# A change to a kernel

A Trainium2 kernel in raw Bass for eight cores. Each change is traced through the code before it is run; then its result is given, and at the end why.

## The inputs

From the reference program:

~~~python
D_MODEL = 1024
BATCH = 8
SEQ = 4096
DEPTH = 1
MLSTM_HEADS = 4
MLSTM_DIM = D_MODEL
MLSTM_HEAD_DIM = MLSTM_DIM // MLSTM_HEADS
MLSTM_CHUNK = 64
CONV_WIDTH = 3
SGU_DIM = D_MODEL
SGU_GROUPS = 8
SGU_GROUP_DIM = SGU_DIM // SGU_GROUPS
SGU_CHUNK = 128
FF_DIM = 4 * D_MODEL
N_BRANCH = 2
N_GATE_ROWS = 4
F_BIAS_LO = 3.0
F_BIAS_HI = 6.0
EPS = 1e-6
IN_SIZES = (2 * MLSTM_DIM, MLSTM_DIM, MLSTM_DIM, SGU_DIM, SGU_DIM, N_BRANCH * D_MODEL, N_GATE_ROWS * MLSTM_HEADS)
D_IN = 2 * MLSTM_DIM + MLSTM_DIM + MLSTM_DIM + SGU_DIM + SGU_DIM + N_BRANCH * D_MODEL + N_GATE_ROWS * MLSTM_HEADS
kernel_name = 'hybrid_mlstm_sgu_block'
def setup_inputs(seed: int = 0) -> dict:
    key = jax.random.key(seed)
    ks = jax.random.split(key, 20)
    D = D_MODEL
    H = MLSTM_HEADS
    nrm = jax.random.normal
    f32 = jnp.float32
    x = nrm(ks[0], (BATCH, SEQ, D), f32)
    c = nrm(ks[1], (BATCH, D), f32)
    w_ada = nrm(ks[2], (DEPTH, D, 6 * D), f32) * (0.5 * D ** -0.5)
    b_ada = 0.01 * nrm(ks[3], (DEPTH, 6 * D), f32)
    norm1_g = 1.0 + 0.01 * nrm(ks[4], (DEPTH, D), f32)
    norm2_g = 1.0 + 0.01 * nrm(ks[5], (DEPTH, D), f32)
    w_in = nrm(ks[6], (DEPTH, D, D_IN), f32) * D ** -0.5
    f_lin = jnp.linspace(F_BIAS_LO, F_BIAS_HI, H, dtype=f32)
    zeros_h = jnp.zeros((H,), f32)
    b_if = jnp.stack([zeros_h, f_lin, zeros_h, f_lin])[None] + 0.1 * nrm(ks[7], (DEPTH, N_GATE_ROWS, H), f32)
    conv_w = nrm(ks[8], (DEPTH, CONV_WIDTH, 2 * MLSTM_DIM), f32) * CONV_WIDTH ** -0.5
    conv_b = 0.01 * nrm(ks[9], (DEPTH, 2 * MLSTM_DIM), f32)
    mh_g = 1.0 + 0.01 * nrm(ks[10], (DEPTH, MLSTM_DIM), f32)
    ln_v_g = 1.0 + 0.01 * nrm(ks[11], (DEPTH, SGU_DIM), f32)
    ln_v_b = 0.01 * nrm(ks[12], (DEPTH, SGU_DIM), f32)
    w_s = nrm(ks[13], (DEPTH, SGU_GROUPS, SGU_CHUNK, SGU_CHUNK), f32) * SGU_CHUNK ** -0.5
    b_s = 1.0 + 0.1 * nrm(ks[14], (DEPTH, SGU_GROUPS, SGU_CHUNK), f32)
    w_out = nrm(ks[15], (DEPTH, D, D), f32) * D ** -0.5
    w1 = nrm(ks[16], (DEPTH, D, FF_DIM), f32) * D ** -0.5
    w2 = nrm(ks[17], (DEPTH, FF_DIM, D), f32) * FF_DIM ** -0.5
    normf_g = 1.0 + 0.01 * nrm(ks[18], (D,), f32)
    return {'x': x, 'c': c, 'w_ada': w_ada, 'b_ada': b_ada, 'norm1_g': norm1_g, 'norm2_g': norm2_g,
            'w_in': w_in, 'b_if': b_if, 'conv_w': conv_w, 'conv_b': conv_b, 'mh_g': mh_g,
            'ln_v_g': ln_v_g, 'ln_v_b': ln_v_b, 'w_s': w_s, 'b_s': b_s, 'w_out': w_out,
            'w1': w1, 'w2': w2, 'normf_g': normf_g}
~~~

## The kernel

This version passes the check below. Parts that the changes do not touch are left out, as marked.

~~~python
import numpy as np
import ml_dtypes
from contextlib import ExitStack
import concourse.bass as bass
import concourse.mybir as mybir
from concourse.bass_utils import run_bass_kernel_spmd
F32 = mybir.dt.float32
BF16 = mybir.dt.bfloat16
ALU = mybir.AluOpType
AF = mybir.ActivationFunctionType
D = 1024
S = 4096
NT = 32
DIN = 8208
EPS = 1e-6
ARENA_WORDS = 52992
ENGS = ["pe", "act", "dve", "pool", "sp"]
class Res:
    __slots__ = ("name", "lw", "rd")
    def __init__(self, name):
        self.name = name
        self.lw = None
        self.rd = []
class DSem:
    __slots__ = ("handle", "n", "last")
    def __init__(self, handle):
        self.handle = handle
        self.n = 0
        self.last = None
class Op:
    __slots__ = ("eng", "fn", "deps", "gid", "seg", "signal", "dsem", "dval", "count", "occ", "lat",
                 "pos", "fin", "nrem", "succ", "rdy", "waits", "is_bar", "line", "soft", "_excl", "rank")
SYNC_LAT = 0.35
class Sched:
    def __init__(self):
        self.all = []
        self.res = {}
        self.seg = 0
        self.by_rank = set()
        self.lead = 0
    def R(self, *key):
        r = self.res.get(key)
        if r is None:
            r = Res(key)
            self.res[key] = r
        return r
    def op(self, eng, fn, reads=(), writes=(), dsem=None, occ=0.3, lat=None):
        o = Op()
        o.eng = eng
        o.fn = fn
        o.gid = len(self.all)
        o.rank = o.gid - self.lead
        o.seg = self.seg
        o.signal = False
        o.dsem = dsem
        o.dval = 0
        o.count = 0
        o.occ = occ
        o.lat = occ if lat is None else lat
        o.is_bar = False
        import sys as _sys
        f_ = _sys._getframe(1)
        while f_.f_code.co_name != "build_program" and f_.f_back is not None and f_.f_code.co_name not in ("chunk_pair", "prep_part", "p2_proj", "ffn1"):
            f_ = f_.f_back
        o.line = f_.f_lineno
        deps = {}
        soft = set()
        hard = set()
        def add(d, is_soft=False):
            if d is not None and d.seg == o.seg:
                deps[d.gid] = d
                (soft if is_soft else hard).add(d.gid)
        excl = [r for r in reads if r.name[0] == "bank" and r not in writes]
        if excl:
            reads = [r for r in reads if r.name[0] != "bank"]
        for r in reads:
            add(r.lw)
        for w in writes:
            add(w.lw)
            for rr in w.rd:
                add(rr)
        for w in excl:
            lw = w.lw
            if lw is not None:
                add(lw, is_soft=(lw.eng == eng and w in getattr(lw, "_excl", ())))
            for rr in w.rd:
                add(rr)
        o._excl = excl
        writes = list(writes) + excl
        if dsem is not None:
            add(dsem.last, is_soft=True)
            dsem.n += 1
            o.dval = 16 * dsem.n
            dsem.last = o
        o.soft = soft - hard
        o.deps = list(deps.values())
        for r in reads:
            if r.rd and r.rd[-1].seg != o.seg:
                r.rd = []
            r.rd.append(o)
        for w in writes:
            w.lw = o
            w.rd = []
        self.all.append(o)
        return o
    def barrier(self):
        self.seg += 1
    def schedule(self):
        import heapq
        nseg = self.seg + 1
        segs = [[] for _ in range(nseg)]
        for o in self.all:
            segs[o.seg].append(o)
        order = {e: [] for e in ENGS}
        for si, ops in enumerate(segs):
            for o in ops:
                o.succ = []
                o.nrem = len(o.deps)
                o.rdy = 0.0
            for o in ops:
                for d in o.deps:
                    d.succ.append(o)
            urgent = si in self.by_rank
            ready = {e: [] for e in ENGS}
# ... lines 125 to 179 left out
        for e in ENGS:
            seen = {}
            for o in order[e]:
# ... lines 183 to 197 left out
                for key, (val, d) in need.items():
                    seen[key] = val
                    if d.dsem is None:
                        d.signal = True
                    o.waits.append(d)
        for e in ENGS:
            c = 0
# ... lines 205 to 209 left out
def build_program(debug=False, stop_after=99):
    nc = bass.Bass("TRN2", target_bir_lowering=False)
    SCH = Sched()
    R = SCH.R
    def din(name, shape, dt=F32):
        return nc.dram_tensor(name, list(shape), dt, kind="ExternalInput").ap()
    x = din("x", [S, D])
    c_b = din("c_b", [128, 8])
    w_ada = din("w_ada", [D, 6 * D])
    b_ada = din("b_ada", [1, 6 * D])
    n1gb = din("n1gb", [128, D])
    n2gp = din("n2gp", [128, 8])
    w_in = din("w_in", [D, DIN])
    bifb = din("bifb", [128, 512])
    cwp = din("cwp", [128, 48])
    cbp = din("cbp", [128, 16])
    mhgb = din("mhgb", [128, D])
    lngb = din("lngb", [128, D])
    lnbb = din("lnbb", [128, D])
    wsT = din("wsT", [128, 1024])
    bsp = din("bsp", [128, 8])
# ... lines 231 to 234 left out
    cmask = din("cmask", [128, 640])
    identb = din("identb", [128, 128], BF16)
    out = nc.dram_tensor("out", [S, D], F32, kind="ExternalOutput").ap()
    sk = "ExternalOutput" if debug else "Internal"
    mod_d = nc.dram_tensor("mod_d", [6 * D], F32, kind=sk).ap()
    mix_d = nc.dram_tensor("mix_d", [S, D], BF16, kind=sk).ap()
    hf_d = [nc.dram_tensor(f"hf{j}_d", [S, 256], F32, kind=sk).ap() for j in range(2)]
    wq_d = [nc.dram_tensor(f"wq{j}_d", [128, 8, 768], BF16, kind=sk).ap() for j in range(4)]
    wg_d = [nc.dram_tensor(f"wg{j}_d", [128, 8, 512], BF16, kind=sk).ap() for j in range(4)]
    mixa_d = nc.dram_tensor("mixa_d", [S, D], BF16, kind=sk).ap()
    x1_d = nc.dram_tensor("x1_d", [S, D], F32, kind=sk).ap()
    es = ExitStack()
    with es:
        arena = es.enter_context(nc.sbuf_tensor("arena", [128, ARENA_WORDS], F32))
        ps_all = es.enter_context(nc.psum_tensor("ps", [128, 4096], F32))[:, :]
        banks = [ps_all[:, i * 512:(i + 1) * 512] for i in range(8)]
        esem = {e: es.enter_context(nc.semaphore(f"sem_{e}")) for e in ENGS}
        nsem = [0]
        def new_dsem():
            nsem[0] += 1
            return DSem(es.enter_context(nc.semaphore(f"dsem{nsem[0]}")))
        ptr = [0]
        def alloc(shape, dt=F32):
            n = 1
            for s_ in shape[1:]:
                n *= s_
            nb = n * (4 if dt == F32 else 2)
            nb = (nb + 31) // 32 * 32
            off = ptr[0]
            ptr[0] += nb
            assert (ptr[0] <= top[0] or off >= top[0]) and ptr[0] <= ARENA_WORDS * 4, ("arena overflow", ptr[0], top[0])
            ap = arena[:, off // 4:(off + nb) // 4]
            if dt != F32:
                ap = ap.bitcast(dt)
            ap = ap[:, 0:n]
            if len(shape) == 3:
                ap = ap.rearrange("p (a b) -> p a b", a=shape[1], b=shape[2])
            return ap
        top = [ARENA_WORDS * 4]
        def alloc_top(shape, dt=F32):
            n = 1
            for s_ in shape[1:]:
                n *= s_
            nb = (n * (4 if dt == F32 else 2) + 31) // 32 * 32
            top[0] -= nb
            save = ptr[0]
            ptr[0] = top[0]
            ap = alloc(shape, dt)
            ptr[0] = save
            return ap
        def bank_bf(i):
            return banks[i][:, :].bitcast(BF16)
        def PB(i):
            return R("bank", i)
        def nfree(ap):
            n = 1
            for s_ in ap.shape[1:]:
                n *= s_
            return n
        def E(eng, fn, reads=(), writes=(), occ=0.3):
            return SCH.op(eng, fn, reads, writes, occ=occ)
        def DMA(q, o_ap, i_ap, reads, writes, sem, **kw):
            if q == "pool":
                sem = new_dsem()
            nbytes = nfree(o_ap) * o_ap.shape[0] * (4 if o_ap.dtype == F32 else 2)
            return SCH.op(q, lambda e, o_ap=o_ap, i_ap=i_ap, kw=kw: e.dma_start(out=o_ap, in_=i_ap, **kw),
                          reads, writes, dsem=sem, occ=0.4 if q == "sp" else 1.5, lat=3.0 + nbytes / (200e3 if q == 'sp' else 120e3))
        def MMG(items, reads, writes):
            def fn(e, items=items):
                ins = None
                for (o_, l_, r_, st, sp) in items:
                    ins = e.matmul(o_, l_, r_, start=st, stop=sp)
                return ins
            t = 0.0
            for (o_, l_, r_, st, sp) in items:
                t += max(64, nfree(r_)) * 0.000417 * (4 if l_.dtype == F32 else 1) + 0.0025
            return SCH.op("pe", fn, reads, writes, occ=t, lat=t + 0.15)
        def TRG(items, reads, writes):
            def fn(e, items=items):
                ins = None
                for (o_, i_) in items:
                    ins = e.transpose(o_, i_, ident)
                return ins
            t = 0.065 * len(items)
            return SCH.op("pe", fn, reads, writes, occ=t, lat=t + 0.15)
        def ACTF(o_, i_, func, reads, writes, eng="act", **kw):
            t = 0.17 + nfree(o_) * 0.000833 + (0.19 if "accum_out" in kw else 0.0)
            t += 0.093 * sum(not isinstance(kw.get(n_, 1.0), float) for n_ in ("scale", "bias"))
            return SCH.op("act", lambda e, o_=o_, i_=i_, func=func, kw=kw: e.activation(o_, i_, func, **kw),
                          reads, writes, occ=t)
        def vcost(eng, o_):
            if eng == "dve":
                return 0.16 if nfree(o_) < 16 else 0.18 + nfree(o_) * 0.00104
            return 0.15 + nfree(o_) * 0.0022
        def TS(eng, o_, i_, s1, s2, op0, op1, reads, writes):
            t = vcost(eng, o_) if eng == "dve" else 0.2 + nfree(o_) * 0.0012
            if op1 is None:
                return E(eng, lambda e, o_=o_, i_=i_: e.tensor_scalar(o_, i_, s1, None, op0), reads, writes, t)
            return E(eng, lambda e, o_=o_, i_=i_: e.tensor_scalar(o_, i_, s1, s2, op0, op1), reads, writes, t)
        def TT(eng, o_, a_, b_, op, reads, writes):
            return E(eng, lambda e, o_=o_, a_=a_, b_=b_, op=op: e.tensor_tensor(o_, a_, b_, op), reads, writes,
                     0.6 if op == ALU.pow else vcost(eng, o_))
        def STT(o_, a_, sc, b_, op0, op1, reads, writes):
            return E("dve", lambda e, o_=o_, a_=a_, sc=sc, b_=b_, op0=op0, op1=op1:
                     e.scalar_tensor_tensor(o_, a_, sc, b_, op0, op1), reads, writes, vcost("dve", o_))
        def RSTD(ve_ap, out_ap, r_in, r_out):
            return TT("pool", out_ap, ve_ap, neghalf[:, 0:1], ALU.pow, [r_in, RC], [r_out])
        csem = new_dsem()
        RC = R("consts")
        ident = alloc([128, 128], BF16)
        cm = alloc([128, 640])
        maskF = cm[:, 0:128]
        maskB = cm[:, 128:256]
        ones = cm[:, 256:384]
        maskFq = cm[:, 384:512]
        maskBq = cm[:, 512:640]
        neghalf = alloc([128, 8])
        cB = alloc([128, 8])
        bifs = alloc([128, 512])
        cws = alloc([128, 48])
        cbs = alloc([128, 16])
        bss = alloc([128, 8])
        n2gs = alloc([128, 8])
        for (dst, src) in [(ident, identb), (cm, cmask), (cB, c_b), (bifs, bifb), (cws, cwp), (cbs, cbp),
                           (bss, bsp), (n2gs, n2gp)]:
            DMA("sp", dst, src, [], [RC], csem)
        E("pool", lambda e: e.memset(neghalf, -0.5), [], [RC])
        hT = alloc([128, 8, S], BF16)
        base_persist = ptr[0]
        def RH(i):
            return R("hT", i)
        cact = alloc([128, 8])
        csig = alloc([128, 8])
        bada_s = alloc([1, 6 * D])
        NW0 = 4
        rowb = [alloc([1, 512]) for _ in range(NW0)]
        wst = [alloc([128, 8, 512]) for _ in range(NW0)]
        wst_sem = [new_dsem() for _ in range(NW0)]
        row_sem = [new_dsem() for _ in range(NW0)]
        DMA("sp", bada_s[0:1, :], b_ada[0:1, :], [], [RC], csem)
        ACTF(cact, cB, AF.Silu, [RC], [R("cact")])
        RMOD = R("mod_d")
        for nb in range(12):
            b = nb % NW0
            DMA("sp", wst[b], w_ada[:, nb * 512:(nb + 1) * 512].rearrange("(kc p) n -> p kc n", p=128),
                [], [R("wst", b)], wst_sem[b])
            MMG([(banks[b][0:1, 0:512], cact[:, kc:kc + 1], wst[b][:, kc, :], kc == 0, kc == 7) for kc in range(8)],
                [R("cact"), R("wst", b)], [PB(b)])
            TT("dve", rowb[b][0:1, :], banks[b][0:1, 0:512], bada_s[0:1, nb * 512:(nb + 1) * 512], ALU.add,
               [PB(b), RC], [R("rowb", b)])
            DMA("sp", mod_d[nb * 512:(nb + 1) * 512].rearrange("(o n) -> o n", o=1), rowb[b][0:1, :],
                [R("rowb", b)], [RMOD], row_sem[b])
        SCH.barrier()
        ptr[0] = base_persist
        wsgu = alloc([128, 8, 3072], BF16)
        wsgu_sem = new_dsem()
        RW = R("lnc")
        RWs = [R("wsgu", 0), R("wsgu", 1)]
        wss = alloc([128, 8, 128], BF16)
        def p2_weight_loads(after):
            DMA("pool", wsgu[:, :, 0:2048], w_in[:, 4096:6144].rearrange("(kc p) n -> p kc n", p=128), after, [RWs[0]], None)
            DMA("pool", wsgu[:, :, 2048:3072], w_in[:, 7168:8192].rearrange("(kc p) n -> p kc n", p=128), after, [RWs[1]], None)
            DMA("pool", wss, wsT.rearrange("p (g q) -> p g q", g=8), after, [R("wss")], None)
        lgs = alloc([128, D])
        lbs = alloc([128, D])
        DMA("sp", lgs, lngb, [], [RW], wsgu_sem)
        DMA("sp", lbs, lnbb, [], [RW], wsgu_sem)
        base_p2w = ptr[0]
        A1b = alloc([128, D])
        B1b = alloc([128, D])
        tln = alloc([128, D])
        n1s = tln
        p1sem = new_dsem()
        DMA("sp", n1s, n1gb, [], [R("p1c")], p1sem)
        DMA("sp", A1b, mod_d[1024:2048].partition_broadcast(128), [RMOD], [R("p1c")], p1sem)
        DMA("sp", B1b, mod_d[0:1024].partition_broadcast(128), [RMOD], [R("p1c")], p1sem)
        STT(A1b, A1b, 1.0, n1s, ALU.add, ALU.mult, [R("p1c")], [R("A1b")])
        NXB = 2
        xb = [alloc([128, D]) for _ in range(NXB)]
        xsem = [new_dsem() for _ in range(NXB)]
        junk = alloc([128, D], BF16)
        ss = alloc([128, 64])
        t1 = [alloc([128, D])]
        xh = [alloc([128, D], BF16)] * 2
        def phase1_tile(i):
            k3, k2 = i % NXB, i % 2
            DMA("sp", xb[k3], x[i * 128:(i + 1) * 128, :], [], [R("xb", k3)], xsem[k3])
            ACTF(junk, xb[k3], AF.Square, [R("xb", k3)], [R("junk"), R("ss", i)], accum_out=ss[:, i:i + 1])
            TS("dve", ss[:, 32 + i:33 + i], ss[:, i:i + 1], 1.0 / D, EPS, ALU.mult, ALU.add, [R("ss", i)], [R("ve", i)])
            RSTD(ss[:, 32 + i:33 + i], ss[:, i:i + 1], R("ve", i), R("rs", i))
            STT(t1[0], xb[k3], ss[:, i:i + 1], A1b, ALU.mult, ALU.mult, [R("xb", k3), R("rs", i), R("A1b")], [R("t1", 0)])
            TT("dve", xh[k2], t1[0], B1b, ALU.add, [R("t1", 0), R("p1c")], [R("xh", 0)])
            TRG([(bank_bf(7)[:, kc * 128:(kc + 1) * 128], xh[k2][:, kc * 128:(kc + 1) * 128]) for kc in range(8)],
                [R("xh", 0), RC], [PB(7)])
            ACTF(hT[:, :, i * 128:(i + 1) * 128], bank_bf(7).rearrange("p (a b) -> p a b", a=8, b=128), AF.Copy,
                 [PB(7)], [RH(i)])
        wg = alloc_top([128, 8, 16], BF16)
        DMA("pool", wg, w_in[:, 8192:8208].rearrange("(kc p) n -> p kc n", p=128), [], [R("wg")], None)
        precast = []
        for h in range(4):
            for j, c0 in enumerate((0, 1024, 2048)):
                precast.append((wq_d[h][:, :, j * 256:(j + 1) * 256], c0 + h * 256, R("wq_d", h, j)))
        for h in range(4):
            for j, c0 in enumerate((3072, 6144)):
                precast.append((wg_d[h][:, :, j * 256:(j + 1) * 256], c0 + h * 256, R("wg_d", h, j)))
        def cast_weights(i):
            if 8 <= i < 8 + len(precast):
                dst, c0, rr = precast[i - 8]
                DMA("pool", dst, w_in[:, c0:c0 + 256].rearrange("(kc p) n -> p kc n", p=128), [R("ss", i)], [rr], None)
        sg = [alloc([128, D])]
        gu = [alloc([128, D]) for _ in range(2)]
        gv = [alloc([128, D]) for _ in range(2)]
        vn = [alloc([128, D], BF16)] * 2
        yb = alloc([128, D])
        mxb = [alloc([128, D], BF16)] * 2
        mxb_sem = [new_dsem()] * 2
        st2 = alloc([128, 32 * 16])
        def RM(i):
            return R("mix_d", i)
        def p2_proj(i):
            for g in range(6):
                MMG([(banks[g][:, 0:512], hT[:, kc, i * 128:(i + 1) * 128], wsgu[:, kc, g * 512:(g + 1) * 512],
                      kc == 0, kc == 7) for kc in range(8)], [RH(i)] + RWs, [PB(g)])
        phase1_tile(0)
        phase1_tile(1)
        p2_weight_loads([R("ss", 1)])
        p2_proj(0)
        for i in range(NT):
            k = i % 2
            sb = i * 16
            if i + 2 < NT:
                phase1_tile(i + 2)
                cast_weights(i + 2)
            def act_u():
                for hh in range(2):
                    cs = slice(hh * 512, (hh + 1) * 512)
                    ACTF(gu[k][:, cs], banks[hh][:, :], AF.Gelu, [PB(hh)], [R("gu", k, hh)])
            def act_v():
                for hh in range(2):
                    cs = slice(hh * 512, (hh + 1) * 512)
                    ACTF(gv[k][:, cs], banks[2 + hh][:, :], AF.Gelu, [PB(2 + hh)], [R("gv", k, hh)])
                    E("dve", lambda e, o_=st2[:, sb + hh * 6:sb + hh * 6 + 6], i_=gv[k][:, cs]: e.bn_stats(o_, i_),
                      [R("gv", k, hh)], [R("st2", i, hh)])
            def act_m():
                for hh in range(2):
                    cs = slice(hh * 512, (hh + 1) * 512)
                    ACTF(sg[0][:, cs], banks[4 + hh][:, :], AF.Sigmoid, [PB(4 + hh)], [R("sg", 0, hh)])
            if i % 2 == 0:
                act_u(); act_v(); act_m()
            else:
                act_m(); act_v(); act_u()
            if i + 1 < NT:
                p2_proj(i + 1)
            E("dve", lambda e, o_=st2[:, sb + 12:sb + 14], i_=st2[:, sb:sb + 12]: e.bn_aggr(o_, i_),
              [R("st2", i, 0), R("st2", i, 1)], [R("mv", i)])
            TS("dve", st2[:, sb + 14:sb + 15], st2[:, sb + 13:sb + 14], EPS, None, ALU.add, None,
               [R("mv", i)], [R("ve2", i)])
            RSTD(st2[:, sb + 14:sb + 15], st2[:, sb + 15:sb + 16], R("ve2", i), R("rs2", i))
            STT(tln, gv[k], st2[:, sb + 12:sb + 13], lgs, ALU.subtract, ALU.mult,
                [R("gv", k, 0), R("gv", k, 1), R("mv", i), RW], [R("tln")])
            STT(vn[k], tln, st2[:, sb + 15:sb + 16], lbs, ALU.mult, ALU.add, [R("tln"), R("rs2", i), RW], [R("vn", 0)])
            for rnd in range(2):
                bk = 6
                MMG([(banks[bk][:, (g8 % 4) * 128:(g8 % 4 + 1) * 128], wss[:, g8, :], vn[k][:, g8 * 128:(g8 + 1) * 128],
                      True, True) for g8 in range(4 * rnd, 4 * rnd + 4)], [R("vn", 0), R("wss")], [PB(bk)])
                for g8 in range(4 * rnd, 4 * rnd + 4):
                    gs = slice(g8 * 128, (g8 + 1) * 128)
                    STT(yb[:, gs], banks[bk][:, (g8 % 4) * 128:(g8 % 4 + 1) * 128], bss[:, g8:g8 + 1], gu[k][:, gs],
                        ALU.add, ALU.mult, [PB(bk), RC, R("gu", k, g8 // 4)], [R("yb", g8)])
            TT("pool", mxb[k], yb, sg[0], ALU.mult,
               [R("yb", g8) for g8 in range(8)] + [R("sg", 0, 0), R("sg", 0, 1)], [R("mxb", 0)])
            DMA("sp", mix_d[i * 128:(i + 1) * 128, :], mxb[k], [R("mxb", 0)], [RM(i)], mxb_sem[k])
        SCH.barrier()
        ptr[0] = base_persist
        if stop_after <= 2:
            return finish(nc, SCH, esem, None)
        gsc = {nm: alloc([128, 128]) for nm in ["uF", "sF", "uB", "sB"]}
        wvi = alloc([128, 256])
        base_heads = ptr[0]
        G = alloc([128, 32, 16])
        SPf = alloc([128, 128])
        SPb = alloc([128, 128])
        tmpe = alloc([128, 128])
        RG = R("gates")
        for i in range(NT):
            MMG([(banks[0][:, i * 16:(i + 1) * 16], hT[:, kc, i * 128:(i + 1) * 128], wg[:, kc, :], kc == 0, kc == 7)
                 for kc in range(8)], [RH(i), R("wg")], [PB(0)])
        TT("dve", G.rearrange("p a b -> p (a b)"), banks[0][:, :], bifs, ALU.add, [PB(0), RC], [RG])
        for (SPx, c0, key) in [(SPf, 4, "SPf"), (SPb, 12, "SPb")]:
            ACTF(tmpe.rearrange("p (a b) -> p a b", a=32, b=4), G[:, :, c0:c0 + 4], AF.Exp, [RG], [R("tmpe")], scale=-1.0)
            ACTF(SPx, tmpe, AF.Ln, [R("tmpe")], [R(key)], bias=1.0)
        MMG([(banks[1][:, 0:128], maskF, SPf, True, True)], [R("SPf"), RC], [PB(1)])
        MMG([(banks[1][:, 128:256], maskB, SPb, True, True)], [R("SPb"), RC], [PB(1)])
        MMG([(banks[1][:, 256:384], ones, SPf, True, True)], [R("SPf"), RC], [PB(1)])
        MMG([(banks[1][:, 384:512], ones, SPb, True, True)], [R("SPb"), RC], [PB(1)])
        RGS = R("gsc")
        ACTF(gsc["sF"], banks[1][:, 256:384], AF.Exp, [PB(1)], [RGS], scale=-1.0)
        ACTF(gsc["sB"], banks[1][:, 384:512], AF.Exp, [PB(1)], [RGS], scale=-1.0)
        TT("dve", tmpe.rearrange("p (a b) -> p a b", a=32, b=4), banks[1][:, 0:128].rearrange("p (a b) -> p a b", a=32, b=4),
           G[:, :, 0:4], ALU.add, [PB(1), RG, R("SPf"), R("SPb")], [R("tmpe")])
        ACTF(gsc["uF"], tmpe, AF.Exp, [R("tmpe")], [RGS])
        TT("dve", tmpe.rearrange("p (a b) -> p a b", a=32, b=4), banks[1][:, 128:256].rearrange("p (a b) -> p a b", a=32, b=4),
           G[:, :, 8:12], ALU.add, [PB(1), RG, RGS], [R("tmpe")])
        ACTF(gsc["uB"], tmpe, AF.Exp, [R("tmpe")], [RGS])
        for ci, nm in enumerate(["F", "B"]):
# ... lines 540 to 546 left out
        ptr[0] = base_heads
        NS = 10
# ... lines 549 to 573 left out
        NSM = 8
        sml = alloc([128, NSM * 8])
        E("pool", lambda e: e.memset(halo, 0.0), [], [R("halo", c_) for c_ in range(4)])
        def RHF(hh_, i):
            return R("hf_d", hh_ % 2, i)
        def load_qkv(h):
            DMA("sp", wqkv, wq_d[h], [R("wq_d", h, j) for j in range(3)], [R("wqkv")], wqkv_sem)
        def load_og(h):
            DMA("sp", wog, wg_d[h], [R("wg_d", h, j) for j in range(2)], [R("wog")], wog_sem)
            DMA("sp", mhs[h % 2], mhgb[:, h * 256:(h + 1) * 256], [], [R("mhs", h % 2)], mhs_sem[h % 2])
        free_slots = list(range(NS))
        slot_of = {}
        BQ = [0, 1]
        BV, BOG, BN, BD = 2, 3, {"F": 4, "B": 5}, 6
        qctr = [0]
        def conv_w(h, ct):
            return (0 if ct < 2 else 8) + h * 2 + (ct % 2)
# ... lines 591 to 602 left out
        def prep_qk(h, b, ct):
# ... lines 604 to 609 left out
            RA = R("acc", a)
# ... lines 611 to 619 left out
            else:
                ACTF(kTb[b % 2][:, ct - 2, :], ac, AF.Silu, [RA, RC], [R("kT", b % 2, ct - 2)], bias=cbs[:, cti:cti + 1])
        def prep_v(h, b, pr):
            sl = slot_of[(h, b)]
            for j in range(2):
# ... lines 625 to 636 left out
        def prep_s(h, b):
# ... lines 638 to 652 left out
            ACTF(ktS[sl].rearrange("p a b -> p (a b)"), bank_bf(BV), AF.Copy, [PB(BV)], [R("kt", sl)])
        def prep_part(h, b, m):
            if m == 0:
                if b == 0:
# ... lines 657 to 708 left out
        def chunk_pair(hF, iF, hB, iB):
# ... lines 710 to 713 left out
            RSM = R("sml", t % NSM)
            if hF is not None:
                recur("F", hF, iF)
            if hB is not None:
                bsl = slice(iB * 128, (iB + 1) * 128)
                k3 = t % 3
                DMA("sp", hfi[k3], hf_d[hB % 2][bsl, :], [RHF(hB, iB)], [R("hfi", k3)], hfi_sem[k3])
# ... lines 721 to 723 left out
                RT = R("tg", k2)
# ... lines 725 to 749 left out
                DMA("sp", hf_d[hF % 2][fsl, :], hfo[k2], [R("hfo", k2)], [RHF(hF, iF)], hfo_sem[k2])
# ... lines 751 to 759 left out
                DMA("sp", mixa_d[bsl, hB * 256:(hB + 1) * 256], mxo[k2], [R("mxo", k2)], [R("mixa_d", iB, hB)], mxo_sem[k2])
# ... lines 761 to 777 left out
        ptr[0] = 0
        if stop_after <= 3:
            return finish(nc, SCH, esem, None)
        ptr[0] = base_persist - 8 * S * 2
        top[0] = ARENA_WORDS * 4
# ... lines 783 to 787 left out
        RWO = R("wo")
        RWF = R("wf")
# ... lines 790 to 803 left out
        DMA("sp", g1s, mod_d[2048:3072].partition_broadcast(128), [RMOD], [RWO], wosem)
        DMA("sp", g2s, mod_d[5120:6144].partition_broadcast(128), [RMOD], [RWF], wfsem)
        DMA("sp", nfs, nfgb, [], [RWF], wfsem)
        DMA("sp", A2p, mod_d[4096:5120].rearrange("(c p) -> p c", p=128), [RMOD], [RWF], wfsem,
            allow_slow_non_contiguous=True)
        DMA("sp", B2p, mod_d[3072:4096].rearrange("(c p) -> p c", p=128), [RMOD], [RWF], wfsem,
            allow_slow_non_contiguous=True)
# ... lines 811 to 822 left out
        def RX1(i):
            return R("x1_d", i)
# ... lines 825 to 828 left out
            DMA("sp", mxi[k3], mix_d[ts_, :], [RM(i)], [R("mxi", k3)], mxi_sem[k3])
            DMA("sp", xi[k3], x[ts_, :], [], [R("xi", k3)], xi_sem[k3])
            DMA("sp", mai[k3], mixa_d[ts_, :], [R("mixa_d", i, hh_) for hh_ in range(4)], [R("mai", k3)], mai_sem[k3])
# ... lines 832 to 842 left out
            DMA("sp", x1_d[ts_, :], x1o[k], [R("x1o", k)], [RX1(i)], x1o_sem[k])
        SCH.barrier()
        ptr[0] = base_p4
# ... lines 846 to 858 left out
        NG = S // 256
        for g in range(NG):
# ... lines 861 to 865 left out
                DMA("sp", xg[kg][:, s_, :], x1_d[ts_, :], [RX1(i)], [R("xg", kg, s_)], xg_sem[kg][s_])
# ... lines 867 to 877 left out
            rh2 = [R("h2T", kg, 0), R("h2T", kg, 1)]
            def ffn1(ft):
                bk = ft % 3
                MMG([(banks[bk][:, 0:256], w1s[:, kc, ft * 128:(ft + 1) * 128], h2T[kg][:, kc, :], kc == 0, kc == 7)
                     for kc in range(8)], rh2 + RW1, [PB(bk)])
# ... lines 883 to 911 left out
                out_ops.append(DMA("sp", out[ts_, :], tf[s_], [R("tf", s_, 0), R("tf", s_, 1)], [R("out", i)], ob_sem[s_]))
        return finish(nc, SCH, esem, out_ops)
def finish(nc, SCH, esem, out_ops):
    order = SCH.schedule()
    def replay(e, h):
        for o in order[e]:
            for d in o.waits:
                if d.dsem is not None:
                    h.wait_ge(d.dsem.handle, d.dval)
                else:
                    h.wait_ge(esem[d.eng], d.count)
            if o.fn is None:
                if o.signal:
                    h.nop().then_inc(esem[e], 1)
                continue
            ins = o.fn(h)
            if o.dsem is not None:
                ins.then_inc(o.dsem.handle, 16)
            elif o.signal:
                ins.then_inc(esem[e], 1)
    with nc.Block() as block:
        @block.tensor
        def _(h):
            replay("pe", h)
        @block.scalar
        def _(h):
            replay("act", h)
        @block.vector
        def _(h):
            replay("dve", h)
        @block.gpsimd
        def _(h):
            replay("pool", h)
        @block.sync
        def _(h):
            replay("sp", h)
    return nc
def host_inputs(b, x, c, w_ada, b_ada, norm1_g, norm2_g, w_in, b_if, conv_w, conv_b, mh_g,
                ln_v_g, ln_v_b, w_s, b_s, w_out, w1, w2, normf_g):
    f = np.float32
    def bc(v):
        return np.ascontiguousarray(np.broadcast_to(np.asarray(v, f).reshape(1, -1), (128, v.size)))
# ... lines 954 to 956 left out
    cm = np.concatenate([mF, mB, np.ones((128, 128), f), mF / 16.0, mB / 16.0], axis=1)
    cw = np.asarray(conv_w[0], f)
    cwp = np.ascontiguousarray(cw.reshape(3, 16, 128).transpose(2, 1, 0).reshape(128, 48))
    cbp = np.ascontiguousarray(np.asarray(conv_b[0], f).reshape(16, 128).T)
# ... lines 961 to 983 left out
def kernel(**inputs):
    inputs = {k: np.asarray(v) for k, v in inputs.items()}
    nc = build_program()
    in_maps = [host_inputs(b, **inputs) for b in range(8)]
    res = run_bass_kernel_spmd(nc, in_maps, core_ids=list(range(8)))
    return np.stack([np.asarray(r["out"], dtype=np.float32) for r in res.results], axis=0)
~~~

## The check

Each version is built for the chip and then run in the instruction-level simulator with its race detector on. The run must end, and the outputs must be finite and agree with the reference within bounds. A version can fail by a data race, a semaphore race, a deadlock, NaN or inf, wrong values, a read of memory that it has not written, or a refusal by the build. The simulator fills memory that was never written with NaN and refuses most reads of bytes that still belong to an earlier tile.

## Change 1, to the kernel above

~~~diff
--- before.py
+++ after.py
@@ -60,7 +60,7 @@
         o.is_bar = False
         import sys as _sys
         f_ = _sys._getframe(1)
-        while f_.f_code.co_name != "build_program" and f_.f_back is not None and f_.f_code.co_name not in ("chunk_pair", "prep_part", "p2_proj", "ffn1"):
+        while f_.f_code.co_name != "build_program" and f_.f_back is not None and f_.f_code.co_name not in ("chunk_pair", "prep_part", "p2_proj", "p2_gates", "norm1_a", "norm1_b", "norm1_t", "mod_part", "mod_load", "ffn1"):
             f_ = f_.f_back
         o.line = f_.f_lineno
         deps = {}
@@ -103,6 +103,16 @@
             w.rd = []
         self.all.append(o)
         return o
+    def alias(self, old, new):
+        prev = []
+        for key in old:
+            r = self.R(*key)
+            prev += ([r.lw] if r.lw is not None else []) + r.rd
+        prev = list({o.gid: o for o in prev}.values())
+        for key in new:
+            r = self.R(*key)
+            assert r.lw is None and not r.rd, key
+            r.rd = list(prev)
     def barrier(self):
         self.seg += 1
     def schedule(self):
@@ -299,7 +309,7 @@
             nbytes = nfree(o_ap) * o_ap.shape[0] * (4 if o_ap.dtype == F32 else 2)
             return SCH.op(q, lambda e, o_ap=o_ap, i_ap=i_ap, kw=kw: e.dma_start(out=o_ap, in_=i_ap, **kw),
                           reads, writes, dsem=sem, occ=0.4 if q == "sp" else 1.5, lat=3.0 + nbytes / (200e3 if q == 'sp' else 120e3))
-        def MMG(items, reads, writes):
+        def MMG(items, reads, writes, share=1):
             def fn(e, items=items):
                 ins = None
                 for (o_, l_, r_, st, sp) in items:
@@ -308,6 +318,7 @@
             t = 0.0
             for (o_, l_, r_, st, sp) in items:
                 t += max(64, nfree(r_)) * 0.000417 * (4 if l_.dtype == F32 else 1) + 0.0025
+            t /= share
             return SCH.op("pe", fn, reads, writes, occ=t, lat=t + 0.15)
         def TRG(items, reads, writes):
             def fn(e, items=items):
@@ -363,73 +374,111 @@
         base_persist = ptr[0]
         def RH(i):
             return R("hT", i)
-        cact = alloc([128, 8])
-        csig = alloc([128, 8])
-        bada_s = alloc([1, 6 * D])
-        NW0 = 4
-        rowb = [alloc([1, 512]) for _ in range(NW0)]
-        wst = [alloc([128, 8, 512]) for _ in range(NW0)]
-        wst_sem = [new_dsem() for _ in range(NW0)]
-        row_sem = [new_dsem() for _ in range(NW0)]
-        DMA("sp", bada_s[0:1, :], b_ada[0:1, :], [], [RC], csem)
-        ACTF(cact, cB, AF.Silu, [RC], [R("cact")])
+        SCH.by_rank.add(SCH.seg)
         RMOD = R("mod_d")
-        for nb in range(12):
-            b = nb % NW0
-            DMA("sp", wst[b], w_ada[:, nb * 512:(nb + 1) * 512].rearrange("(kc p) n -> p kc n", p=128),
-                [], [R("wst", b)], wst_sem[b])
-            MMG([(banks[b][0:1, 0:512], cact[:, kc:kc + 1], wst[b][:, kc, :], kc == 0, kc == 7) for kc in range(8)],
-                [R("cact"), R("wst", b)], [PB(b)])
-            TT("dve", rowb[b][0:1, :], banks[b][0:1, 0:512], bada_s[0:1, nb * 512:(nb + 1) * 512], ALU.add,
-               [PB(b), RC], [R("rowb", b)])
-            DMA("sp", mod_d[nb * 512:(nb + 1) * 512].rearrange("(o n) -> o n", o=1), rowb[b][0:1, :],
-                [R("rowb", b)], [RMOD], row_sem[b])
-        SCH.barrier()
-        ptr[0] = base_persist
-        wsgu = alloc([128, 8, 3072], BF16)
-        wsgu_sem = new_dsem()
-        RW = R("lnc")
-        RWs = [R("wsgu", 0), R("wsgu", 1)]
+        G = alloc_top([128, 32, 16])
+        wsgu = [alloc([128, 8, 512], BF16) for _ in range(6)]
         wss = alloc([128, 8, 128], BF16)
-        def p2_weight_loads(after):
-            DMA("pool", wsgu[:, :, 0:2048], w_in[:, 4096:6144].rearrange("(kc p) n -> p kc n", p=128), after, [RWs[0]], None)
-            DMA("pool", wsgu[:, :, 2048:3072], w_in[:, 7168:8192].rearrange("(kc p) n -> p kc n", p=128), after, [RWs[1]], None)
-            DMA("pool", wss, wsT.rearrange("p (g q) -> p g q", g=8), after, [R("wss")], None)
         lgs = alloc([128, D])
         lbs = alloc([128, D])
-        DMA("sp", lgs, lngb, [], [RW], wsgu_sem)
-        DMA("sp", lbs, lnbb, [], [RW], wsgu_sem)
-        base_p2w = ptr[0]
         A1b = alloc([128, D])
         B1b = alloc([128, D])
-        tln = alloc([128, D])
-        n1s = tln
-        p1sem = new_dsem()
-        DMA("sp", n1s, n1gb, [], [R("p1c")], p1sem)
-        DMA("sp", A1b, mod_d[1024:2048].partition_broadcast(128), [RMOD], [R("p1c")], p1sem)
-        DMA("sp", B1b, mod_d[0:1024].partition_broadcast(128), [RMOD], [R("p1c")], p1sem)
-        STT(A1b, A1b, 1.0, n1s, ALU.add, ALU.mult, [R("p1c")], [R("A1b")])
-        NXB = 2
+        NXB = 3
         xb = [alloc([128, D]) for _ in range(NXB)]
         xsem = [new_dsem() for _ in range(NXB)]
-        junk = alloc([128, D], BF16)
+        xh = [alloc([128, D], BF16) for _ in range(2)]
         ss = alloc([128, 64])
-        t1 = [alloc([128, D])]
-        xh = [alloc([128, D], BF16)] * 2
-        def phase1_tile(i):
-            k3, k2 = i % NXB, i % 2
-            DMA("sp", xb[k3], x[i * 128:(i + 1) * 128, :], [], [R("xb", k3)], xsem[k3])
-            ACTF(junk, xb[k3], AF.Square, [R("xb", k3)], [R("junk"), R("ss", i)], accum_out=ss[:, i:i + 1])
+        st2 = alloc([128, 4 * 16])
+        wg = alloc([128, 8, 16], BF16)
+        cact = alloc([128, 8])
+        bada = alloc([128, 512])
+        row = alloc([128, 512])
+        wst = alloc([128, 8, 512])
+        base_mod = ptr[0]
+        bsem = new_dsem()
+        msem = new_dsem()
+        wasem = [new_dsem() for _ in range(8)]
+        wst2 = wst.rearrange("p a b -> p (a b)")
+        wad = [wsgu[4 + j].bitcast(F32).rearrange("p a b -> p (a b)") for j in range(2)]
+        wad += [wst2[:, 0:2048], wst2[:, 2048:4096]] + [alloc([128, 2048]) for _ in range(4)]
+        n1s = lgs
+        for j in range(4):
+            DMA("sp", bada[32 * j:32 * j + 1, :], b_ada[0:1, j * 512:(j + 1) * 512], [], [R("bada")], bsem)
+        ACTF(cact, cB, AF.Silu, [RC], [R("cact")])
+        def load_x(i):
+            DMA("sp", xb[i % NXB], x[i * 128:(i + 1) * 128, :], [], [R("xb", i % NXB)], xsem[i % NXB])
+        for kc in range(8):
+            DMA("sp", wad[kc], w_ada[kc * 128:(kc + 1) * 128, 0:2048], [], [R("wad", kc)], wasem[kc])
+            if kc == 1:
+                load_x(0)
+                DMA("sp", n1s, n1gb, [], [R("lgs")], msem)
+        load_x(1)
+        def p2_weight_loads():
+            for n, g in enumerate((2, 3, 0, 1, 4, 5)):
+                c0 = 4096 + g * 512 if g < 4 else 7168 + (g - 4) * 512
+                DMA("pool", wsgu[g], w_in[:, c0:c0 + 512].rearrange("(kc p) n -> p kc n", p=128),
+                    [R("wad", 4)] if n == 0 else [], [R("wsgu", g)], None)
+                if n == 2:
+                    DMA("pool", wss, wsT.rearrange("p (g q) -> p g q", g=8), [], [R("wss")], None)
+                    DMA("pool", wg, w_in[:, 8192:8208].rearrange("(kc p) n -> p kc n", p=128), [], [R("wg")], None)
+        for kc in range(8):
+            MMG([(banks[0][32 * j:32 * j + 1, 0:512], cact[:, kc:kc + 1], wad[kc][:, j * 512:(j + 1) * 512], kc == 0, kc == 7)
+                 for j in range(4)], [R("cact"), R("wad", kc)], [PB(0)], share=3)
+            if kc == 4:
+                for j in range(2):
+                    SCH.alias([("wad", j)], [("wsgu", 4 + j)])
+                p2_weight_loads()
+        lnsem = new_dsem()
+        for j in range(4):
+            pr = slice(32 * j, 32 * j + 1)
+            TT("dve", row[pr, :], banks[0][pr, :], bada[pr, :], ALU.add, [PB(0), R("bada")], [R("row", j)])
+            MMG([(banks[1 + j][:, 0:512], ones[pr, 0:128], row[pr, :], True, True)], [R("row", j), RC], [PB(1 + j)])
+        for j in range(2):
+            cs = slice(j * 512, (j + 1) * 512)
+            ACTF(B1b[:, cs], banks[1 + j][:, :], AF.Copy, [PB(1 + j)], [R("B1b")])
+            STT(A1b[:, cs], banks[3 + j][:, :], 1.0, n1s[:, cs], ALU.add, ALU.mult, [PB(3 + j), R("lgs")], [R("A1b")])
+        DMA("sp", lgs, lngb, [R("B1b"), R("A1b")], [R("lgs")], lnsem)
+        DMA("sp", lbs, lnbb, [], [R("lbs")], new_dsem())
+        def norm1_a(i):
+            k3 = i % NXB
+            ACTF(xh[i % 2], xb[k3], AF.Square, [R("xb", k3)], [R("xh", i % 2), R("ss", i)], accum_out=ss[:, i:i + 1])
             TS("dve", ss[:, 32 + i:33 + i], ss[:, i:i + 1], 1.0 / D, EPS, ALU.mult, ALU.add, [R("ss", i)], [R("ve", i)])
             RSTD(ss[:, 32 + i:33 + i], ss[:, i:i + 1], R("ve", i), R("rs", i))
-            STT(t1[0], xb[k3], ss[:, i:i + 1], A1b, ALU.mult, ALU.mult, [R("xb", k3), R("rs", i), R("A1b")], [R("t1", 0)])
-            TT("dve", xh[k2], t1[0], B1b, ALU.add, [R("t1", 0), R("p1c")], [R("xh", 0)])
+        def norm1_b(i):
+            k3, k2 = i % NXB, i % 2
+            e = "dve" if i == 0 else "pool"
+            ACTF(xb[k3], xb[k3], AF.Copy, [R("xb", k3), R("rs", i)], [R("xb", k3)], scale=ss[:, i:i + 1])
+            TT(e, xb[k3], xb[k3], A1b, ALU.mult, [R("xb", k3), R("A1b")], [R("xb", k3)])
+            TT(e, xh[k2], xb[k3], B1b, ALU.add, [R("xb", k3), R("B1b")], [R("xh", k2)])
+        def norm1_t(i):
+            k2 = i % 2
             TRG([(bank_bf(7)[:, kc * 128:(kc + 1) * 128], xh[k2][:, kc * 128:(kc + 1) * 128]) for kc in range(8)],
-                [R("xh", 0), RC], [PB(7)])
+                [R("xh", k2), RC], [PB(7)])
             ACTF(hT[:, :, i * 128:(i + 1) * 128], bank_bf(7).rearrange("p (a b) -> p a b", a=8, b=128), AF.Copy,
                  [PB(7)], [RH(i)])
-        wg = alloc_top([128, 8, 16], BF16)
-        DMA("pool", wg, w_in[:, 8192:8208].rearrange("(kc p) n -> p kc n", p=128), [], [R("wg")], None)
+        norm1_a(0)
+        load_x(2)
+        norm1_a(1)
+        norm1_b(0)
+        norm1_t(0)
+        norm1_b(1)
+        norm1_t(1)
+        norm1_a(2)
+        load_x(3)
+        SCH.alias([("wad", kc) for kc in range(2, 8)],
+                  [("sg", k, hh) for k in range(2) for hh in range(2)] + [("gu", k, hh) for k in range(2) for hh in range(2)]
+                  + [("gv", k, hh) for k in range(2) for hh in range(2)] + [("vn", k) for k in range(2)]
+                  + [("mxb",), ("wst",)])
+        ptr[0] = base_mod
+        gu = [alloc([128, D]) for _ in range(2)]
+        gv = [alloc([128, D]) for _ in range(2)]
+        sg = [alloc([128, D]) for _ in range(2)]
+        vn = [alloc([128, D], BF16) for _ in range(2)]
+        mxb = [alloc([128, D], BF16)] * 2
+        mxb_sem = [new_dsem()] * 2
+        bh = alloc([128, 8])
+        TS("dve", wss, wss, 0.5, None, ALU.mult, None, [R("wss")], [R("wss")])
+        TS("dve", bh, bss, 0.5, None, ALU.mult, None, [RC], [R("bh")])
         precast = []
         for h in range(4):
             for j, c0 in enumerate((0, 1024, 2048)):
@@ -441,85 +490,97 @@
             if 8 <= i < 8 + len(precast):
                 dst, c0, rr = precast[i - 8]
                 DMA("pool", dst, w_in[:, c0:c0 + 256].rearrange("(kc p) n -> p kc n", p=128), [R("ss", i)], [rr], None)
-        sg = [alloc([128, D])]
-        gu = [alloc([128, D]) for _ in range(2)]
-        gv = [alloc([128, D]) for _ in range(2)]
-        vn = [alloc([128, D], BF16)] * 2
-        yb = alloc([128, D])
-        mxb = [alloc([128, D], BF16)] * 2
-        mxb_sem = [new_dsem()] * 2
-        st2 = alloc([128, 32 * 16])
+        wst_sem = new_dsem()
+        b2sem = new_dsem()
+        rowsem = new_dsem()
+        def mod_load(n):
+            c0 = 2048 + n * 512
+            DMA("sp", wst, w_ada[:, c0:c0 + 512].rearrange("(kc p) n -> p kc n", p=128), [R("ss", 3 + 3 * n)], [R("wst")], wst_sem)
+            for j in range(4):
+                DMA("sp", bada[32 * j:32 * j + 1, 0:128], b_ada[0:1, c0 + j * 128:c0 + (j + 1) * 128], [], [R("bada")], b2sem)
+        def mod_part(n):
+            c0 = 2048 + n * 512
+            MMG([(banks[6][32 * j:32 * j + 1, 0:128], cact[:, kc:kc + 1], wst[:, kc, j * 128:(j + 1) * 128], kc == 0, kc == 7)
+                 for kc in range(8) for j in range(4)], [R("cact"), R("wst")], [PB(6)], share=3)
+            for j in range(4):
+                pr = slice(32 * j, 32 * j + 1)
+                TT("dve", row[pr, 0:128], banks[6][pr, 0:128], bada[pr, 0:128], ALU.add,
+                   [PB(6), R("bada")], [R("row", j)])
+                DMA("sp", mod_d[c0 + j * 128:c0 + (j + 1) * 128].rearrange("(o n) -> o n", o=1), row[pr, 0:128],
+                    [R("row", j)], [RMOD], rowsem)
         def RM(i):
             return R("mix_d", i)
+        RG = R("gates")
         def p2_proj(i):
-            for g in range(6):
-                MMG([(banks[g][:, 0:512], hT[:, kc, i * 128:(i + 1) * 128], wsgu[:, kc, g * 512:(g + 1) * 512],
-                      kc == 0, kc == 7) for kc in range(8)], [RH(i)] + RWs, [PB(g)])
-        phase1_tile(0)
-        phase1_tile(1)
-        p2_weight_loads([R("ss", 1)])
+            for g in (2, 3, 0, 1, 4, 5):
+                MMG([(banks[g][:, 0:512], hT[:, kc, i * 128:(i + 1) * 128], wsgu[g][:, kc, :],
+                      kc == 0, kc == 7) for kc in range(8)], [RH(i), R("wsgu", g)], [PB(g)])
+        def p2_gates(i):
+            MMG([(banks[6][:, 0:16], hT[:, kc, i * 128:(i + 1) * 128], wg[:, kc, :], kc == 0, kc == 7)
+                 for kc in range(8)], [RH(i), R("wg")], [PB(6)])
+            TT("dve", G[:, i, :], banks[6][:, 0:16], bifs[:, i * 16:(i + 1) * 16], ALU.add, [PB(6), RC], [RG])
         p2_proj(0)
         for i in range(NT):
             k = i % 2
-            sb = i * 16
+            sb = (i % 4) * 16
             if i + 2 < NT:
-                phase1_tile(i + 2)
-                cast_weights(i + 2)
-            def act_u():
-                for hh in range(2):
-                    cs = slice(hh * 512, (hh + 1) * 512)
-                    ACTF(gu[k][:, cs], banks[hh][:, :], AF.Gelu, [PB(hh)], [R("gu", k, hh)])
-            def act_v():
-                for hh in range(2):
-                    cs = slice(hh * 512, (hh + 1) * 512)
-                    ACTF(gv[k][:, cs], banks[2 + hh][:, :], AF.Gelu, [PB(2 + hh)], [R("gv", k, hh)])
-                    E("dve", lambda e, o_=st2[:, sb + hh * 6:sb + hh * 6 + 6], i_=gv[k][:, cs]: e.bn_stats(o_, i_),
-                      [R("gv", k, hh)], [R("st2", i, hh)])
-            def act_m():
-                for hh in range(2):
-                    cs = slice(hh * 512, (hh + 1) * 512)
-                    ACTF(sg[0][:, cs], banks[4 + hh][:, :], AF.Sigmoid, [PB(4 + hh)], [R("sg", 0, hh)])
-            if i % 2 == 0:
-                act_u(); act_v(); act_m()
-            else:
-                act_m(); act_v(); act_u()
+                norm1_b(i + 2)
+            if i + 3 < NT:
+                norm1_a(i + 3)
+                cast_weights(i + 3)
+            if i + 4 < NT:
+                load_x(i + 4)
+            for hh in range(2):
+                cs = slice(hh * 512, (hh + 1) * 512)
+                ACTF(gv[k][:, cs], banks[2 + hh][:, :], AF.Gelu, [PB(2 + hh)], [R("gv", k, hh)])
+                E("dve", lambda e, o_=st2[:, sb + hh * 6:sb + hh * 6 + 6], i_=gv[k][:, cs]: e.bn_stats(o_, i_),
+                  [R("gv", k, hh)], [R("st2", i % 4, hh)], 0.7)
+            for hh in range(2):
+                cs = slice(hh * 512, (hh + 1) * 512)
+                ACTF(gu[k][:, cs], banks[hh][:, :], AF.Gelu, [PB(hh)], [R("gu", k, hh)])
+            for hh in range(2):
+                cs = slice(hh * 512, (hh + 1) * 512)
+                ACTF(sg[k][:, cs], banks[4 + hh][:, :], AF.Tanh, [PB(4 + hh)], [R("sg", k, hh)], scale=0.5)
+            p2_gates(i)
             if i + 1 < NT:
                 p2_proj(i + 1)
+            if i % 3 == 1 and i < 24:
+                mod_load(i // 3)
+            if i % 3 == 0 and 3 <= i < 27:
+                mod_part(i // 3 - 1)
             E("dve", lambda e, o_=st2[:, sb + 12:sb + 14], i_=st2[:, sb:sb + 12]: e.bn_aggr(o_, i_),
-              [R("st2", i, 0), R("st2", i, 1)], [R("mv", i)])
+              [R("st2", i % 4, 0), R("st2", i % 4, 1)], [R("mv", i % 4)])
             TS("dve", st2[:, sb + 14:sb + 15], st2[:, sb + 13:sb + 14], EPS, None, ALU.add, None,
-               [R("mv", i)], [R("ve2", i)])
-            RSTD(st2[:, sb + 14:sb + 15], st2[:, sb + 15:sb + 16], R("ve2", i), R("rs2", i))
-            STT(tln, gv[k], st2[:, sb + 12:sb + 13], lgs, ALU.subtract, ALU.mult,
-                [R("gv", k, 0), R("gv", k, 1), R("mv", i), RW], [R("tln")])
-            STT(vn[k], tln, st2[:, sb + 15:sb + 16], lbs, ALU.mult, ALU.add, [R("tln"), R("rs2", i), RW], [R("vn", 0)])
+               [R("mv", i % 4)], [R("ve2", i % 4)])
+            RSTD(st2[:, sb + 14:sb + 15], st2[:, sb + 15:sb + 16], R("ve2", i % 4), R("rs2", i % 4))
+            rgv = [R("gv", k, 0), R("gv", k, 1)]
+            STT(gv[k], gv[k], st2[:, sb + 12:sb + 13], lgs, ALU.subtract, ALU.mult, rgv + [R("mv", i % 4), R("lgs")], rgv)
+            STT(vn[k], gv[k], st2[:, sb + 15:sb + 16], lbs, ALU.mult, ALU.add, rgv + [R("rs2", i % 4), R("lbs")], [R("vn", k)])
+            if i + 2 < NT:
+                norm1_t(i + 2)
             for rnd in range(2):
-                bk = 6
-                MMG([(banks[bk][:, (g8 % 4) * 128:(g8 % 4 + 1) * 128], wss[:, g8, :], vn[k][:, g8 * 128:(g8 + 1) * 128],
-                      True, True) for g8 in range(4 * rnd, 4 * rnd + 4)], [R("vn", 0), R("wss")], [PB(bk)])
+                MMG([(banks[6][:, (g8 % 4) * 128:(g8 % 4 + 1) * 128], wss[:, g8, :], vn[k][:, g8 * 128:(g8 + 1) * 128],
+                      True, True) for g8 in range(4 * rnd, 4 * rnd + 4)], [R("vn", k), R("wss")], [PB(6)])
                 for g8 in range(4 * rnd, 4 * rnd + 4):
                     gs = slice(g8 * 128, (g8 + 1) * 128)
-                    STT(yb[:, gs], banks[bk][:, (g8 % 4) * 128:(g8 % 4 + 1) * 128], bss[:, g8:g8 + 1], gu[k][:, gs],
-                        ALU.add, ALU.mult, [PB(bk), RC, R("gu", k, g8 // 4)], [R("yb", g8)])
-            TT("pool", mxb[k], yb, sg[0], ALU.mult,
-               [R("yb", g8) for g8 in range(8)] + [R("sg", 0, 0), R("sg", 0, 1)], [R("mxb", 0)])
-            DMA("sp", mix_d[i * 128:(i + 1) * 128, :], mxb[k], [R("mxb", 0)], [RM(i)], mxb_sem[k])
+                    STT(gu[k][:, gs], banks[6][:, (g8 % 4) * 128:(g8 % 4 + 1) * 128], bh[:, g8:g8 + 1], gu[k][:, gs],
+                        ALU.add, ALU.mult, [PB(6), R("bh"), R("gu", k, g8 // 4)], [R("gu", k, g8 // 4)])
+            ryb = [R("gu", k, 0), R("gu", k, 1)]
+            rsg = [R("sg", k, 0), R("sg", k, 1)]
+            STT(mxb[k], sg[k], 1.0, gu[k], ALU.add, ALU.mult, ryb + rsg, [R("mxb")])
+            DMA("sp", mix_d[i * 128:(i + 1) * 128, :], mxb[k], [R("mxb")], [RM(i)], mxb_sem[k])
         SCH.barrier()
         ptr[0] = base_persist
+        top[0] = ARENA_WORDS * 4
         if stop_after <= 2:
             return finish(nc, SCH, esem, None)
         gsc = {nm: alloc([128, 128]) for nm in ["uF", "sF", "uB", "sB"]}
         wvi = alloc([128, 256])
         base_heads = ptr[0]
-        G = alloc([128, 32, 16])
         SPf = alloc([128, 128])
         SPb = alloc([128, 128])
         tmpe = alloc([128, 128])
-        RG = R("gates")
-        for i in range(NT):
-            MMG([(banks[0][:, i * 16:(i + 1) * 16], hT[:, kc, i * 128:(i + 1) * 128], wg[:, kc, :], kc == 0, kc == 7)
-                 for kc in range(8)], [RH(i), R("wg")], [PB(0)])
-        TT("dve", G.rearrange("p a b -> p (a b)"), banks[0][:, :], bifs, ALU.add, [PB(0), RC], [RG])
+        SCH.by_rank.add(SCH.seg)
         for (SPx, c0, key) in [(SPf, 4, "SPf"), (SPb, 12, "SPb")]:
             ACTF(tmpe.rearrange("p (a b) -> p a b", a=32, b=4), G[:, :, c0:c0 + 4], AF.Exp, [RG], [R("tmpe")], scale=-1.0)
             ACTF(SPx, tmpe, AF.Ln, [R("tmpe")], [R(key)], bias=1.0)
~~~

### Trace

1. Hunks in order.
 - `Op.line` lookup gets more function names.
 - `alias(old, new)` copies the last writer and readers of old resources into `rd` of new ones.
 - `MMG` gets `share`, a cost divisor only.
 - The separate modulation phase and its barrier go. `G` moves to the top of the arena, `wsgu` becomes six tiles, and `wad[0..7]` hold 2048 fp32 words each: two over `wsgu[4]`/`wsgu[5]`, two over `wst`, four after `base_mod`. Banks 0 to 4 carry modulation and its broadcast.
 - `norm1_a/b/t` replace `phase1_tile`: three `xb`, two `xh`, bank 7.
 - `ptr[0] = base_mod`, then `gu`, `gv`, `sg`, `vn`, `mxb`, `bh` are allocated. `wss` and `bss` are halved.
 - `mod_load`/`mod_part` spread the other eight column blocks over the main loop through bank 6, `row` and `bada`.
 - `p2_gates` writes `G` per tile. `st2` is a ring of four. Sigmoid becomes Tanh.
 - The gate matmuls after the barrier go. `top[0]` is reset, and two segments enter `by_rank`.

2. Space, in bytes per partition. Constants: 256+2560+32+32+2048+192+64+32+32 = 5248. `hT` 65536 gives 70784. `wsgu` 49152 gives 119936, `wss` 121984, `lgs`/`lbs` 130176, `A1b`/`B1b` 138368, `xb` 150656, `xh` 154752, `ss` 155008, `st2` 155264, `wg` 155520, `cact` 155552, `bada`/`row` 159648, `wst` 176032 (= `base_mod`), and four `wad` 208800. The top is 211968 − 2048 = 209920. It fits by 1120.

3. Do four accumulations open in bank 0 break each other? Outputs are at partitions 0, 32, 64 and 96, one per quadrant, with `kc == 0` starting each. The Trainium skill's PSUM page says a start clears bits over the bank times the quadrants written, so each group keeps its own bits. All use K=128, so there is no second row tile. Closed. `mod_part` uses the same layout in bank 6.

4. The broadcast matmul uses `ones[pr, 0:128]` and `row[pr, :]`, both starting at partition 32j, K=1. Row tiles differ with j, but the targets are banks 1+j, distinct. Columns 0..1023 are the shift: `B1b` reads banks 1 and 2. Columns 1024..2047 are the scale: `A1b` reads banks 3 and 4. Correct mapping.

5. `n1s = lgs`: does the later `lngb` load overwrite it too soon? That DMA writes `R("lgs")`, whose `rd` holds both `STT`s reading `n1s`. Closed. The `bada` loads share `bsem`, but each writes `R("bada")`, so each hard-depends on the previous one. Counts 16 to 64 are therefore met in order.

6. `wsgu[4]`/`wsgu[5]` over `wad[0]`/`wad[1]`: at `kc == 4` the alias gives `("wsgu", 4+j)` the load and the matmul of `("wad", j)`, both already traced. The weight DMA waits for them. Closed.

7. Mod blocks: `mod_load` at i = 1, 4, ..., 22 gives n = 0..7, and `mod_part` at i = 3, 6, ..., 24 gives n = 0..7. Columns 2048..6143 are covered. Later readers start at 2048, 3072, 4096 and 5120, so the missing 0..2047 is not read in printed code. `R("ss", 24)` for n=7 was traced at i=21. `row` is rewritten only after its DMA, a reader of `R("row", j)`.

8. `xh` as the junk of Square: at i=0, `norm1_b(2)` fills `xh[0]`, `norm1_a(3)` writes `xh[1]` after transpose 1, then `norm1_t(2)` reads `xh[0]`. At i=1, `norm1_a(4)` writes `xh[0]` after transpose 2. At the end, i=29 handles tile 31. `load_x(i+4)` uses slot (i+1)%3, already consumed by `norm1_b(i+1)`. Closed.

9. Arithmetic: `wss` and `bh` halved give half the spatial term; times `gu` times (1 + tanh(z/2)) equals the sigmoid gate. Closed. The `st2` slot i%4 carries resources with i%4, so reuse is ordered.

10. The overlay at `base_mod`. Offsets: `gu` 0..8191, `gv` 8192..16383, `sg` 16384..24575, `vn` 24576..28671, `mxb` 28672..30719, `bh` 30720..30751. The four last `wad` tiles cover 0..32767, and `wad[7]` is 24576..32767. So `bh` lies inside `wad[7]`, at its words 1536..1543. These are columns 1536..1543 of the j=3 slice, on all partitions.

11. Does the alias list name `bh`? It lists `sg`, `gu`, `gv`, `vn`, `("mxb",)` and `("wst",)`. There is no `("bh",)`. The write is `TS("dve", bh, bss, 0.5, ..., [RC], [R("bh")])`: its only dependency is `RC`. Nothing in `deps` ties it to the `wad[7]` load from `sp` or to the `kc == 7` matmul on `pe`.

12. Can DVE queue order close this? It would if `bh` were emitted after the `row` additions, which wait for bank 0's last matmul. But `schedule` builds the queues from `nrem`, `rdy` and a `ready` heap per engine, not in trace order; its picking lines are left out. By printed costs, `bh` is ready when `RC` is. `cact` also needs `RC`, then the eight matmul groups take about 4 × 512 × 0.000417 × 4 / 3 ≈ 1.14 µs each, about 9 µs in all. DVE's `row` additions become ready only after that. DVE has little else ready then, so a list scheduler puts `bh` first even when ranking by `rank`.

13. Consequence in that order: DVE writes 32 bytes of `wad[7]` before the `kc == 7` matmul reads them. Neither side waits for the other. If `bh` lands between load and matmul, eight columns of the scale are wrong. The write and the matmul's read are also an unordered pair for the race detector, which reports before any output comparison.

14. Remaining places: `G` at 209920 is outside the overlay and read after the barrier. `top[0]` is reset only then; what the heads phase places there is in lines left out. `wg` is loaded after the barrier-free start and read by `p2_gates` through `R("wg")`. The halving of `wss` writes `R("wss")` after its DMA and before the first use.

15. Weighing: aliasing, PSUM groups and rings close. The one open access is the write of `bh` into `wad[7]` with no edge to its load or reader; only a DVE queue kept in trace order would hide it, and the scheduler is built to reorder by readiness. The forecast is a data race on those SBUF bytes, with wrong values as its later face.

Verdict before the run: it fails with a data race (chance of passing: 12 in 100).

### Result

The version failed with a data race.

~~~text
RaceCondition: Single-core race (core 0)
READ(arena) without proper synchronization with prior op WRITE(arena) which is DVE instruction #4, but this READ is only synchronized with DVE instructions through #0.
Prior Instruction I-22096 : DVE TensorScalarPtr out=[dt.float32@arena_set+51688:[[52992, 128], [1, 8]]] in=[dt.float32@arena_set+1296:[[52992, 128], [1, 8]], 0.5] op0=AluOpType.mult reverse0=False op1=AluOpType.bypass reverse1=False apply_transpose=False is_tensor_scalar_addr=False is_scalar_tensor_tensor=False is_tensor_tensor_scan=False negate_second_output=False 
Current Instruction I-86 :  PE Matmult out=[dt.float32@ps_set+393216:[[4096, 1], [1, 512]]] in=[dt.float32@arena_set+51688:[[52992, 128], [1, 512]], dt.float32@arena_set+38887:[[52992, 128], [1, 1]]] start_tensor_calc=False stop_tensor_calc=True tile_size=(128, 32) tile_position=(0, 96)  update:S[sem_pe]++1
~~~

## Trying a fix

Steps 10 and 11 found it. The prior write at word 51688 is `bh`, byte 206752, or `wad[7]` plus 1536 words; the current `Matmult` is the `kc == 7`, `j == 3` product, whose `cact` word is 38887. `("bh",)` must join the alias list.

~~~diff
--- before.py
+++ after.py
@@ -469,5 +469,5 @@
                   [("sg", k, hh) for k in range(2) for hh in range(2)] + [("gu", k, hh) for k in range(2) for hh in range(2)]
                   + [("gv", k, hh) for k in range(2) for hh in range(2)] + [("vn", k) for k in range(2)]
-                  + [("mxb",), ("wst",)])
+                  + [("mxb",), ("wst",), ("bh",)])
         ptr[0] = base_mod
         gu = [alloc([128, D]) for _ in range(2)]
~~~

The write of `bh` now inherits the load and the matmul of `wad[7]`, both traced before the alias, so DVE waits for the last reader. The key is new there, so the assert holds. No space is added, and no cycle: no traced modulation step needs `bh`. The other tiles of the overlay are already listed. What remains is a fault that the race hid, perhaps in left-out lines of the heads phase. Chance of passing: 86 in 100.

The patched version passed the check.

The pass bears out the forecast: the detector no longer reports the `bh` write, though the patched version was not run on a chip. The patch cures the fault with edges from the overlaid tiles' accesses; for the matmuls the extra ones cost little order, since bank 0 already chains them. It gives up only the early issue of `bh`, and keeps the overlay. The left-out heads phase, named as a risk, raised nothing in this run.

## Why change 1 failed

Inside one segment, `op` finds the dependencies of a compute operation only through the resource names in `reads` and `writes`; it does not compare addresses. A tile laid over another under a new name gets its direct edges to the old accesses from `SCH.alias`, and only for the names listed. Before change 1, `SCH.barrier()` stood between the modulation phase and the reuse of its space, and there was no `bh`.

A chip would be exposed as well. The Trainium skill's architecture page says that engines run in parallel unless a semaphore orders them. Depending on timing, the matmul reads halved `bss` values. Not run.

The trace in hindsight. The forecast of a data race was right. Steps 10 and 11 decided it, and they hold.

Step 12 rested on the left-out picking lines of `schedule`. The message settles what matters there: the write ran before the read, so it was not queued behind the `row` additions, and no wait covers it. It numbers the write DVE instruction #4, so literal first place in the queue is not shown. Step 15 is too narrow where it says that only trace order would hide the fault: any DVE order with `bh` behind a `row` addition would put the write after the last matmul.

The missing edge to the load of `wad[7]`, in step 11, follows from the same missing name; no pair with that load is in the message. The patched version adds the edges to the load and to its reader. Its pass agrees with steps 3 to 9 in the simulator only.

To carry over. When a barrier is replaced by a hand-written alias list, compute the offset of every tile allocated after the pointer reset, small ones included. Check that each tile overlapping an old buffer either has its resource name in the list, with that buffer on the old side, or is ordered after the old accesses by another chain of dependencies.
